# A change to a kernel

A Trainium2 kernel in Tile. Each change is traced through the code before it is run; then its result is given, and at the end why.

## The inputs

From the reference program:

~~~python
D_MODEL = 1024
BATCH = 1
SEQ = 256
DEPTH = 2
HEAD_DIM = 64
N_Q_HEADS = 8
N_KV_HEADS = 2
Q_PER_KV = N_Q_HEADS // N_KV_HEADS
ATTN_WIDTH = N_Q_HEADS * HEAD_DIM
KV_WIDTH = N_KV_HEADS * HEAD_DIM
N_BRANCH = 3
SSM_WIDTH = D_MODEL - ATTN_WIDTH
SSM_GROUP = 16
N_SSM_GROUPS = SSM_WIDTH // SSM_GROUP
SSM_STATE = 64
MIX_WIDTH = ATTN_WIDTH + SSM_WIDTH
PROJ_WIDTH = ATTN_WIDTH + 6 * KV_WIDTH + N_BRANCH * N_Q_HEADS + SSM_WIDTH
CMP_LEN = 32
CMP_STRIDE = 16
SLC_LEN = 64
N_SEL = 16
WINDOW = 512
Q_BLOCK = 128
DT_MIN = 1e-3
DT_MAX = 1e-1
D_FF = 2816
N_EXPERTS = 8
TOP_K = 2
N_DENSE = (DEPTH + 1) // 2
N_MOE = DEPTH // 2
DEEPNORM_ALPHA = (2.0 * DEPTH) ** 0.25
DEEPNORM_BETA = (8.0 * DEPTH) ** -0.25
LN_EPS = 1e-5
RMS_EPS = 1e-6
kernel_name = 'hybrid_nsa_s5_moe_deepnorm_block'
~~~

The reference program's inputs, by name, type and shape:

~~~text
x: float32 [1, 256, 1024]
c: float32 [1, 1024]
w_in: float32 [2, 1024, 1816]
cmp_pos_k: float32 [2, 32, 64]
cmp_pos_v: float32 [2, 32, 64]
cmp_w1_k: float32 [2, 32, 64, 64]
cmp_w2_k: float32 [2, 64, 64]
cmp_w1_v: float32 [2, 32, 64, 64]
cmp_w2_v: float32 [2, 64, 64]
ssm_a_re: float32 [2, 32, 64]
ssm_a_im: float32 [2, 32, 64]
ssm_log_dt: float32 [2, 32]
ssm_b_re: float32 [2, 32, 64, 16]
ssm_b_im: float32 [2, 32, 64, 16]
ssm_c_re: float32 [2, 32, 16, 64]
ssm_c_im: float32 [2, 32, 16, 64]
ssm_d: float32 [2, 32, 16]
ssm_w_glu: float32 [2, 512, 512]
norm_attn: float32 [2, 512]
norm_ssm: float32 [2, 512]
w_out: float32 [2, 1024, 1024]
ada_w: float32 [2, 1024, 6144]
ada_b: float32 [2, 6144]
ln_g: float32 [2, 2, 1024]
ln_b: float32 [2, 2, 1024]
ffn_w_gate: float32 [1, 1024, 2816]
ffn_w_up: float32 [1, 1024, 2816]
ffn_w_down: float32 [1, 2816, 1024]
moe_router: float32 [1, 1024, 8]
moe_w_gate: float32 [1, 8, 1024, 2816]
moe_w_up: float32 [1, 8, 1024, 2816]
moe_w_down: float32 [1, 8, 2816, 1024]
~~~

## The kernel

This version passes the check below. Parts that the changes do not touch are left out, as marked.

~~~python
import math
from contextlib import ExitStack
import concourse.bass as bass
import concourse.tile as tile
from concourse import mybir
from concourse.masks import make_identity
F32 = mybir.dt.float32
F32R = mybir.dt.float32r
BF = mybir.dt.bfloat16
I32 = mybir.dt.int32
U32 = mybir.dt.uint32
AF = mybir.ActivationFunctionType
OP = mybir.AluOpType
# ... lines 14 to 16 left out
KT = 8
SEQ = 256
NT = 2
DEPTH = 2
ALPHA = (2.0 * DEPTH) ** 0.25
D_FF = 2816
NB = D_FF // 256
NEXP = 8
LN_EPS = 1e-5
RMS_EPS = 1e-6
NEG = -1.0e30
# ... lines 28 to 37 stand in the diff
TAPS = {}
class Trunk:
    def __init__(self, tc, ctx, io):
        self.tc, self.nc, self.ctx, self.io = tc, tc.nc, ctx, io
        self.cp = ctx.enter_context(tc.tile_pool(name="const", bufs=1))
        self.rawp = ctx.enter_context(tc.tile_pool(name="raw", bufs=4))
        self.act = ctx.enter_context(tc.tile_pool(name="act", bufs=1))
        self.ps = ctx.enter_context(tc.tile_pool(name="ps", bufs=1, space=PSUM))
# ... lines 46 to 49 left out
    def bank(self, tag="B"):
        return self.ps.tile([128, 512], F32, tag=tag, name="bank" + tag, bufs={"A": 2, "B": 3, "C": 2, "D": 1}[tag])
# ... lines 52 to 63 left out
    def split(self, src, dst_view=None, m=512, into=None):
        nc = self.nc
        H, L = into or (self.mx.tile([128, self.wide], F32R, tag=n, name=n, bufs=self.nhl)[:, :m] for n in "HL")
        if dst_view is None and len(src.shape) == 3:
# ... lines 68 to 70 left out
        nc.scalar.activation(Hv, src, AF.Copy)
# ... lines 72 to 78 left out
    def consts(self):
        nc, cp = self.nc, self.cp
        self.ident = cp.tile([128, 128], F32, name="ident")
        make_identity(nc, self.ident)
        self.identb = cp.tile([128, 128], BF, name="identb")
        nc.vector.tensor_copy(self.identb, self.ident)
        self.ones = cp.tile([128, 128], F32, name="ones")
        nc.vector.memset(self.ones, 1.0)
        self.mhalf = cp.tile([128, 1], F32, name="mhalf")
        nc.vector.memset(self.mhalf, -0.5)
        stage = self.mx.tile([128, 8, 128], F32, tag="qT", name="stage", bufs=1)
        self.stage = stage
        zz = stage[:, 6, :]
        nc.vector.memset(zz, 0.0)
        cm = stage[:, 7, :]
        nc.gpsimd.affine_select(out=cm, in_=zz, compare_op=OP.is_ge, fill=NEG,
                                base=0, pattern=[[-1, 128]], channel_multiplier=1)
        self.cmask = cp.tile([128, 2, 128], BF, name="cmask")
        for i in range(2):
            nc.vector.tensor_copy(self.cmask[:, i, :], cm)
        self.kmask = cp.tile([128, NT, 16], F32, name="kmask")
        for tt in range(NT):
            nc.gpsimd.affine_select(out=self.kmask[:, tt, :], in_=zz[:, 0:16], compare_op=OP.is_ge,
                                    fill=NEG, base=128 * tt - 31, pattern=[[-16, 16]],
                                    channel_multiplier=1)
        self.bm = cp.tile([128, 8], F32, name="bm")
        nc.vector.tensor_reduce(self.bm, self.ident.rearrange("p (h n) -> p h n", h=8),
                                axis=AX.X, op=OP.add)
    def params(self):
        nc, cp, io = self.nc, self.cp, self.io
        self.mod = [cp.tile([128, 48], F32, name=f"mod{l}") for l in range(DEPTH)]
# ... lines 110 to 114 left out
        first = self.ada_unit(0, 0, 0)
        ldt = cp.tile([16, 2, 2], F32, name="ldt")
# ... lines 117 to 121 left out
        self.early = [first, self.ada_unit(0, 0, 1)]
# ... lines 123 to 132 left out
        self.mod = [cp.tile([128, 48], F32, name=f"mod{l}") for l in range(DEPTH)]
        pt = self.bank("C")
        nc.tensor.transpose(pt[:, :8], stc, self.ident[:8, :8])
        cc = cp.tile([128, 8], F32, name="cc")
        nc.vector.tensor_copy(cc, pt[:, :8])
        th = cp.tile([128, 8], F32, name="cth")
        nc.scalar.activation(th, cc, AF.Tanh, scale=0.5)
        nc.vector.tensor_scalar(th, th, 0.5, 0.5, op0=OP.mult, op1=OP.add)
        self.cpad = cp.tile([128, 8, 32], F32, name="cpad")
        nc.vector.memset(self.cpad, 0.0)
        nc.vector.tensor_mul(self.cpad[:, :, 0], cc, th)
        pt = self.bank("C")
        nc.tensor.transpose(pt[:, :96], stb, self.ident[:96, :96])
        self.adab = cp.tile([128, 96], F32, name="adab")
        nc.vector.tensor_copy(self.adab, pt[:, :96])
        v = self.adab.rearrange("p (l a s k) -> p l a s k", l=2, a=2, s=3)
        for l in range(DEPTH):
            nc.vector.tensor_scalar(v[:, l, :, 1:3, :], v[:, l, :, 1:3, :], 1.0, None, op0=OP.add)
        yield
        self.par = cp.tile([128, 3, DEPTH, 16], F32, name="par")
        for l in range(DEPTH):
            nc.vector.tensor_copy(stg[0:16, l].rearrange("q (e p) -> q e p", e=2),
                                  ldt[:, l].unsqueeze(2).to_broadcast([16, 2, 64]))
            pt = self.bank("C")
# ... lines 157 to 163 left out
        for l in range(DEPTH):
            pt = self.bank("C")
            nc.tensor.transpose(pt[:, :92], stg[:92, l], self.ident[:92, :92])
            pc = cp.tile([128, 44], F32, name=f"pcol{l}")
            nc.vector.tensor_copy(pc, pt[:, 48:92])
            nc.vector.tensor_scalar(pc[:, 36:40], pc[:, 36:40], 0.25, None, op0=OP.mult)
            self.pcol.append(pc)
        pt = self.bank("C")
        nc.tensor.transpose(pt[:, :64], stn, self.ident[:64, :64])
        self.lnc = cp.tile([128, 2, 4, 8], F32, name="lnc")
# ... lines 174 to 178 left out
    def ada(self, l, ds, early=()):
        nc = self.nc
        pt = self.bank("D")
        for k in range(KT):
            t = early[k] if k < len(early) else self.ada_unit(l, ds, k)
            for q in range(4):
                nc.tensor.matmul(pt[32 * q:32 * q + 32, :], self.cpad[:, k, :], t[:, 512 * q:512 * q + 512],
                                 start=(k == 0), stop=(k == KT - 1))
            yield
        sb = self.mx.tile([128, 512], F32, tag="asb", name="asb", bufs=1)
        nc.scalar.activation(sb, pt, AF.Copy)
# ... lines 190 to 196 left out
    def ada_v(self, l, units):
        nc = self.nc
        for u in units:
            t = self.raw().rearrange("p (k n) -> p k n", k=KT)
            nc.sync.dma_start(t, self.io["ada_w"][l][:, 256 * u:256 * u + 256].rearrange("(k p) n -> p k n", p=128))
            acc = self.mx.tile([128, 256], F32, tag="asb", name="acc", bufs=1)
            for k in range(KT):
                c = self.cpad[:, k, 0:1]
                if k == 0:
                    nc.vector.tensor_scalar(acc, t[:, k], c, None, op0=OP.mult)
                else:
                    nc.vector.scalar_tensor_tensor(acc, t[:, k], c, acc, op0=OP.mult, op1=OP.add)
            pt = self.bank("D")
            for i in range(2):
                nc.tensor.matmul(pt[:, i:i + 1], acc[:, 128 * i:128 * i + 128], self.ones[:, 0:1], start=True, stop=True)
            c = slice(2 * u, 2 * u + 2)
            nc.vector.tensor_add(self.mod[l][:, c], pt[:, 0:2], self.adab[:, 48 * l + 2 * u:48 * l + 2 * u + 2])
            yield
    def gate_row(self, l, i, g=None):
        nc = self.nc
        g = self.act.tile([128, D], F32, tag="grow", name="grow") if g is None else g
        for hf in range(2):
            pt = self.bank("D")
            for q in range(4):
                col = 24 * i + 16 + 4 * hf + q
# ... lines 222 to 224 left out
            nc.scalar.activation(g[:, 512 * hf:512 * hf + 512], pt, AF.Copy)
        return g
    def ab_cols(self, l, i):
# ... lines 228 to 233 left out
        A = self.act.tile([128, 8], F32, tag="colA", name="colA", bufs=2)
        B = self.act.tile([128, 8], F32, tag="colB", name="colB", bufs=2)
        nc.vector.tensor_mul(A, self.lnc[:, 0, n, :], sc)
        nc.vector.tensor_mul(B, self.lnc[:, 1, n, :], sc)
        nc.vector.tensor_add(B, B, sh)
        return A, B
    def modulate(self, z, A, B, keep=None):
        nc = self.nc
        if keep is None:
            HL = self.act.tile([128, 2, KT, SEQ], F32R, tag="hHL", name="hHL")
            H, L = HL[:, 0], HL[:, 1]
        for k2 in range(KT // 2):
# ... lines 246 to 250 left out
            if keep is None:
                h = self.t2([128, 2, SEQ])
            else:
                h = keep[:, 2 * k2:2 * k2 + 2, :]
            for a in range(2):
                k = 2 * k2 + a
                src = pt[:, 256 * a:256 * a + 256]
                if a == 0:
                    nc.scalar.activation(h[:, a, :], src, AF.Identity, bias=B[:, k:k + 1], scale=A[:, k:k + 1])
                else:
                    nc.vector.tensor_scalar(h[:, a, :], src, A[:, k:k + 1], B[:, k:k + 1], op0=OP.mult, op1=OP.add)
            if keep is None:
                Hv = H[:, 2 * k2:2 * k2 + 2, :]
                nc.scalar.activation(Hv, h, AF.Copy)
                nc.vector.tensor_sub(L[:, 2 * k2:2 * k2 + 2, :], h, Hv.bitcast(F32))
        return None if keep is not None else (H, L)
    def ln_rows(self, l, i, t=None):
        nc = self.nc
        t = self.raw() if t is None else t
# ... lines 270 to 273 left out
    def residual_norm(self, x, banks, grow, tt):
        nc = self.nc
        st = self.act.tile([128, 2, 6], F32, tag="st", name="st", bufs=2)
        for hf in range(2):
            xs = x[:, tt, 512 * hf:512 * hf + 512]
            t = self.t2([128, 512])
            nc.vector.tensor_mul(t, banks[hf], grow[:, 512 * hf:512 * hf + 512])
            nc.vector.scalar_tensor_tensor(xs, xs, ALPHA, t, op0=OP.mult, op1=OP.add)
            nc.vector.bn_stats(st[:, hf, :], xs)
        self.normalize(x[:, tt, :], st)
    def moments(self, st):
        nc = self.nc
        mv = self.act.tile([128, 2], F32, tag="mv", name="mv", bufs=2)
        nc.vector.bn_aggr(mv, st)
# ... lines 288 to 292 left out
    def normalize(self, xs, st):
        mean, rs = self.moments(st)
# ... lines 295 to 297 left out
        for tt in range(NT):
            nc.gpsimd.tensor_mul(x[:, tt, :], x[:, tt, :], g)
            nc.gpsimd.tensor_add(x[:, tt, :], x[:, tt, :], b)
    def open_mix(self, mx):
        nc = self.nc
        self.mx = mx
# ... lines 304 to 314 left out
        self.kz = mx.tile([128, 2, 2, SEQ], F32, name="kz")
    def clear_mix(self):
        for t in (self.CAr, self.CAi, self.Tp):
            t = t.rearrange("p q d x -> p q (d x)") if len(t.shape) == 4 else t
            self.nc.scalar.activation(t, self.ones[:, 0:1].unsqueeze(2).to_broadcast(list(t.shape)), AF.Copy, scale=0.0)
        for t in (self.Dk, self.kcz, self.kcs, self.kz):
            self.nc.gpsimd.memset(t, 0.0)
    def t2(self, shape, dt=F32):
        return self.mx.tile(shape, dt, tag="t2", name="t2", bufs=self.nt2)
    def e2(self, shape, dt=F32):
        return self.mx.tile(shape, dt, tag="e2", name="e2", bufs=2)
# ... lines 326 to 339 left out
    def ssm_small(self):
        nc, cp = self.nc, self.cp
        v = nc.vector
        tmp = [self.mx.tile([128, 224], F32, tag="t2", name="t2", bufs=5) for _ in range(5)]
        ld, ar, ai = (self.par[:, m].rearrange("p l q -> p (l q)") for m in range(3))
        self.pw = self.mx.tile([128, 2, 5, 32], F32, name="pw")
# ... lines 346 to 423 left out
        return self.mx.tile(shape, F32, tag="sl", name="sl", bufs=3)
# ... lines 425 to 433 left out
    def ssm_tables(self, l, b, c, tag):
# ... lines 435 to 437 left out
        pt = self.bank(tag)
# ... lines 439 to 456 left out
        for gi in range(4):
# ... lines 458 to 491 left out
            for a in range(2):
                pw = self.bank(tag)
# ... lines 494 to 511 left out
        for hf, e in enumerate((self.nc.gpsimd, self.nc.vector)):
# ... lines 513 to 551 left out
    def ssm_scan(self, l, uT):
        nc, mx = self.nc, self.mx
        v, g = nc.vector, nc.gpsimd
        mm = nc.tensor.matmul
        U = mx.tile([128, 16, 64], F32, tag="U", name="U", bufs=1)
# ... lines 557 to 681 left out
        self.nc.scalar.activation(H, src, AF.Identity, scale=col)
        self.nc.vector.scalar_tensor_tensor(L, src, col, H.bitcast(F32), op0=OP.mult, op1=OP.subtract)
# ... lines 684 to 696 left out
        nc, mx = self.nc, self.mx
# ... lines 698 to 741 left out
    def cmp_probs(self, qT, gates):
        nc, mx = self.nc, self.mx
        v = nc.vector
        pt = self.bank("A")
        for j in range(4):
            nc.tensor.matmul(pt[32 * j:32 * j + 32, :256], self.kcz, qT[:, j, :], start=True, stop=True)
        st = mx.tile([128, SEQ], F32, tag="cs", name="cst", bufs=2)
        v.tensor_copy(st, pt[:, :256])
        pt = self.bank("A")
        for tt in range(NT):
# ... lines 752 to 765 left out
        for tt in range(NT):
# ... lines 767 to 769 left out
        pt = self.bank("A")
        for tt in range(NT):
# ... lines 772 to 775 left out
    def attention(self, l, qT, vs, gates, pc, vb, oH, oL):
        nc, mx = self.nc, self.mx
# ... lines 778 to 780 left out
        for tt in range(NT):
            nk = 128 * (tt + 1)
            ts = slice(128 * tt, 128 * tt + 128)
            O = self.bank("A").rearrange("p (j q) -> p j q", j=4)
            for kv in range(2):
# ... lines 786 to 789 left out
                for j in range(4):
                    sp = self.bank().rearrange("p (b n) -> p b n", b=2)[:, :, :nk]
                    mm(sp, qT[:, j, ts], self.kz[:, kv, :, :nk], start=True, stop=False)
                    mm(sp[:, :, nk - 128:], self.identb, self.cmask, start=False, stop=True)
# ... lines 794 to 805 left out
                for b in range(2):
                    for kt in range(tt + 1):
# ... lines 808 to 814 left out
                        else:
                            nc.scalar.activation(ptS, pt, AF.Copy)
                        mm(ov.rearrange("p j q -> p (j q)"), vs[:, kt, b, 64 * kv:64 * kv + 64], ptS,
                           start=(b == 0 and kt == 0), stop=False)
                for j in range(4):
                    mm(ov[:, j, :], vb[:, 2 * j + kv, :], pc[:, ts], start=False, stop=(j == 3))
            sq = self.t2([128, 4, 128])
# ... lines 822 to 824 left out
            rs.append(self.rms_scale(ss[:, 0:1]))
            for j in range(4):
                self.scaled_split(oH[:, j, ts], oL[:, j, ts], O[:, j, :], self.pcol[l][:, 32 + j:33 + j])
        return rs
    def mixer(self, l, x, after=None):
        nc, mx, io = self.nc, self.mx, self.io
        v = nc.vector
        w_in = io["w_in"][l].rearrange("(k p) n -> p k n", p=128)
        A, B = self.ab_cols(l, 0)
        hH, hL = self.modulate(x, A, B)
# ... lines 835 to 839 left out
        done = [0]
        def ada(n):
            while done[0] < n:
                next(todo)
                done[0] += 1
            if n == 16:
                next(todo, None)
# ... lines 847 to 850 left out
        uT = mx.tile([128, 4, SEQ], F32, tag="uT", name="uT", bufs=1)
        for i in range(2):
            t = unit(1304 + 256 * i)
            pt = self.proj_T(t, hH, hL)
            nc.scalar.activation(uT[:, 2 * i:2 * i + 2, :].rearrange("p a t -> p (a t)"), pt, AF.Copy)
# ... lines 856 to 862 left out
        for xi, n in enumerate(("cmp_w1_k", "cmp_w1_v")):
# ... lines 864 to 875 left out
        nc.scalar.activation(self.kz[0:64, 0], kb[0:64], AF.Copy)
# ... lines 877 to 882 left out
        vbk = [self.bank() for _ in range(NT)]
        for k2 in range(4):
            H, L = self.split(t[:, 2 * k2:2 * k2 + 2, :])
            for a in range(2):
                k = 2 * k2 + a
                for tt in range(NT):
                    ts = slice(128 * tt, 128 * tt + 128)
                    self.mm3(vbk[tt][:, :256], hH[:, k, ts], hL[:, k, ts], H[:, 256 * a:256 * a + 256],
                             L[:, 256 * a:256 * a + 256], k == 0, k == KT - 1)
        for tt in range(NT):
            nc.scalar.activation(vs[:, tt].rearrange("p b d -> p (b d)"), vbk[tt][:, :256], AF.Copy)
        t = mx.tile([128, KT, 24], F32, tag="wg", name="wg", bufs=1)
        nc.gpsimd.dma_start(t, w_in[:, :, 1280:1304])
        H, L = self.split(t, lambda z: z.rearrange("p (k n) -> p k n", k=KT), KT * 24)
        gp = self.bank()
        for k in range(KT):
            self.mm3(gp[:24, :256], H[:, 24 * k:24 * k + 24], L[:, 24 * k:24 * k + 24], hH[:, k, :], hL[:, k, :],
                     k == 0, k == KT - 1)
        gT = mx.tile([24, SEQ], F32, tag="gT", name="gT", bufs=1)
        v.tensor_copy(gT, gp[:24, :256])
        gp = self.bank()
        for tt in range(NT):
# ... lines 905 to 910 left out
        qT = mx.tile([128, 4, SEQ], F32, tag="qT", name="qT", bufs=1)
        wq = w_in[:, :, 0:512].rearrange("p k (e j d) -> p k e (j d)", e=2, j=4)
        for i in range(2):
# ... lines 914 to 917 left out
            nc.scalar.activation(qT[:, 2 * i:2 * i + 2, :].rearrange("p a t -> p (a t)"), pt, AF.Copy, scale=0.125)
        ada(11)
        wgl = self.load_kn(io["ssm_w_glu"][l], 4, 512)
        oHL = self.act.tile([128, 2, KT, SEQ], F32R, tag="hHL", name="oHL")
# ... lines 922 to 930 left out
        for hf in range(2):
            c = slice(512 * hf, 512 * hf + 512)
            t = self.raw().rearrange("p (k n) -> p k n", k=4)
            nc.sync.dma_start(t, w[512:1024, c].rearrange("(k p) n -> p k n", p=128))
            bk = self.out_proj(t, oH[:, 4:8], oL[:, 4:8], "C")
            for tt in range(NT):
                y = self.t2([128, 512])
# ... lines 938 to 940 left out
        st = [self.act.tile([128, 2, 6], F32, tag="st", name="st", bufs=2) for _ in range(NT)]
        for hf in range(2):
            c = slice(512 * hf, 512 * hf + 512)
# ... lines 944 to 946 left out
            bk = self.out_proj(t, oH[:, 0:4], oL[:, 0:4], "AC"[hf], hf == 1)
            for tt in range(NT):
                y = self.t2([128, 512])
                v.scalar_tensor_tensor(y, bk[tt], rs_a[tt], grow[:, c], op0=OP.mult, op1=OP.mult)
                v.tensor_add(x[:, tt, c], x[:, tt, c], y)
                v.bn_stats(st[tt][:, hf, :], x[:, tt, c])
        for tt in range(NT):
            self.normalize(x[:, tt, :], st[tt])
    def out_proj(self, t, oH, oL, tag, last=False):
        bk = [self.bank(tag) for _ in range(NT)]
        order = [(k, tt) for k in range(4) for tt in range(NT)]
        if last:
            order.sort(key=lambda z: z[1])
        hl = {}
        for k, tt in order:
            if k not in hl:
                hl[k] = self.split(t[:, k, :])
            ts = slice(128 * tt, 128 * tt + 128)
            self.mm3(bk[tt], oH[:, k, ts], oL[:, k, ts], *hl[k], k == 0, k == 3)
        return bk
    def ffn(self, l, x, fillers, after):
        nc, io = self.nc, self.io
        A, B = self.ab_cols(l, 1)
        hH, hL = self.modulate(x, A, B)
        after()
        wg, wu, wd = (io[n][l // 2] for n in ("ffn_w_gate", "ffn_w_up", "ffn_w_down"))
        bk = [[self.bank("A") for _ in range(2)], [self.bank("C") for _ in range(2)]]
        def up(b):
            out = []
            for w in (wg, wu):
                t = self.raw().rearrange("p (k n) -> p k n", k=8)
                nc.sync.dma_start(t, w[:, 256 * b:256 * b + 256].rearrange("(k p) n -> p k n", p=128))
                out.append(self.proj_T(t, hH, hL))
            s = self.t2([128, 512])
            nc.scalar.activation(s, out[0], AF.Silu)
            nc.vector.tensor_mul(s, s, out[1])
            aa = self.mx.tile([128, 2, 2, SEQ], F32R, tag="uT" if b % 2 else "U", name="aHL", bufs=1)
            aH, aL = aa[:, 0], aa[:, 1]
            nc.scalar.activation(aH.rearrange("p a t -> p (a t)"), s, AF.Copy)
            nc.vector.tensor_sub(aL.rearrange("p a t -> p (a t)"), s, aH.bitcast(F32).rearrange("p a t -> p (a t)"))
            return aH, aL
        def down(b, a_):
            aH, aL = a_
            t = self.raw().rearrange("p (k n) -> p k n", k=2)
            nc.sync.dma_start(t, wd[256 * b:256 * b + 256, :].rearrange("(k p) n -> p k n", p=128))
            order = [(i, tt, hf) for i in range(2) for tt in range(NT) for hf in range(2)]
            if b == NB - 1:
                order.sort(key=lambda z: (z[1], z[2], z[0]))
            hl = {}
            for i, tt, hf in order:
                if (i, hf) not in hl:
                    hl[i, hf] = self.split(t[:, i, 512 * hf:512 * hf + 512])
                ts = slice(128 * tt, 128 * tt + 128)
                self.mm3(bk[tt][hf], aH[:, i, ts], aL[:, i, ts], *hl[i, hf],
                         b == 0 and i == 0, b == NB - 1 and i == 1)
        prev = None
        for b in range(NB):
            cur = up(b)
            if prev is not None:
                down(b - 1, prev)
            prev = cur
            fillers(b)
        down(NB - 1, prev)
        return bk
    def open_moe(self, mo):
        self.mx = mo
        self.nt2 = 2
        self.wide, self.nhl = 1024, NHL
        self.unit = 0
# ... lines 1016 to 1024 stand in the diff
        nc.gpsimd.iota(self.iota, pattern=[[1, 256]], base=0, channel_multiplier=0,
                       allow_small_or_imprecise_dtypes=True)
        self.onesb = cp.tile([128, 128], BF, name="onesb")
        nc.vector.memset(self.onesb, 1.0)
        self.tri = cp.tile([128, 128], BF, name="tri")
        nc.gpsimd.affine_select(out=self.tri, in_=self.onesb, compare_op=OP.is_gt, fill=0.0,
                                base=0, pattern=[[1, 128]], channel_multiplier=-1)
        self.rw = cp.tile([128, KT, 8], F32, name="rw")
        nc.gpsimd.dma_start(self.rw, self.io["moe_router"][0].rearrange("(k p) e -> p k e", p=128))
        self.half2 = cp.tile([128, 64], F32, name="half2")
# ... lines 1035 to 1041 stand in the diff
        v = nc.vector
        def small(shape, name, dt=F32):
            return mx.tile(shape, dt, tag=name, name=name, bufs=1)
        A, B = self.ab_cols(l, 1)
        h = mx.tile([128, KT, SEQ], F32, tag="xH", name="h32", bufs=1)
        self.modulate(x, A, B, keep=h)
        pt = self.bank()
        for k in range(KT):
            for tt in range(NT):
                nc.tensor.matmul(pt[:, 8 * tt:8 * tt + 8], h[:, k, 128 * tt:128 * tt + 128], self.rw[:, k, :],
                                 start=(k == 0 and tt == 0), stop=(k == KT - 1 and tt == NT - 1))
# ... lines 1053 to 1059 left out
        for tt in range(NT):
# ... lines 1061 to 1067 left out
        M = small([128, NT, 8], "M", BF)
        v.tensor_add(M, eq[:, 0], eq[:, 1])
        pt = self.bank()
        for tt in range(NT):
            nc.tensor.matmul(pt[:, 16:24], self.onesb, M[:, tt, :], start=(tt == 0), stop=(tt == 1))
        for tt in range(NT):
# ... lines 1074 to 1095 left out
        v.tensor_tensor(ok, sk.unsqueeze(1).to_broadcast([128, npl, 8]), self.caps, op=OP.is_le)
        fit = small([128, npl], "fit")
        v.tensor_reduce(fit, ok, axis=AX.X, op=OP.min)
        plan = small([128, 1], "plan")
        v.memset(plan, float(npl))
        for i in range(npl - 1, -1, -1):
            d = small([128, 1], "pland")
            v.tensor_scalar(d, plan, -1.0, float(i), op0=OP.mult, op1=OP.add)
            v.scalar_tensor_tensor(plan, d, fit[:, i:i + 1], plan, op0=OP.mult, op1=OP.add)
        self.plan = small([128, 1], "plani", U32)
        v.tensor_copy(self.plan, plan)
# ... lines 1107 to 1133 left out
    def moe_up_unit(self, w, b):
        t = self.moe_raw().rearrange("p (k n) -> p k n", k=8)
        self.nc.sync.dma_start(t, w[:, :, 256 * b:256 * b + 256].rearrange("o (k p) n -> p (o k) n", p=128))
        return t
    def moe_down_unit(self, w, b):
        t = self.moe_raw().rearrange("p (k n) -> p k n", k=2)
        self.nc.sync.dma_start(t, w[:, 256 * b:256 * b + 256, :].rearrange("o (k p) n -> p (o k) n", p=128))
        return t
    def weights(self, e):
        return [self.io[n][0, bass.ds(e, 1)] for n in ("moe_w_gate", "moe_w_up", "moe_w_down")]
    def prefetch(self, n):
        wg, wu, _ = self.weights(0)
        for i in range(len(self.ready), len(self.ready) + n):
            self.ready["gu"[i % 2], i // 2] = self.moe_up_unit((wg, wu)[i % 2], i // 2)
    def gather(self, wanted, xH, xL, out, pos=None):
        nc, mx = self.nc, self.mx
# ... lines 1150 to 1152 left out
        tiles = []
        for place, o, w, ch in wanted:
            col = [self.pos[:, tt, place:place + 1] if pos is None else pos[tt] for tt in range(NT)]
            for tt in range(NT):
                self.sel = v.tensor_scalar(sel[:, tt, n:n + w], self.iota[:, o:o + w], col[tt], None, op0=OP.is_equal)
            tiles.append((n, w, ch))
# ... lines 1159 to 1163 left out
        for k2 in range(KT // 2):
# ... lines 1165 to 1174 left out
            h = self.t2([128, 2, 256])
            for a in range(2):
                k = 2 * k2 + a
                src = pt[:, 256 * a:256 * a + n]
                A, B = self.mA[:, k:k + 1], self.mB[:, k:k + 1]
                if a and pos is not None:
                    v.tensor_scalar(h[:, a, 0:n], src, A, B, op0=OP.mult, op1=OP.add)
                else:
                    nc.scalar.activation(h[:, a, 0:n], src, AF.Identity, bias=B, scale=A)
            ks = slice(2 * k2, 2 * k2 + 2)
            for s, w, ch in tiles:
                c = self.chunks[ch[0]]
                Hv = c[:, ks, 0:w]
                Lv = self.chunks[ch[1]][:, ks, :] if w == 128 else c[:, ks, 64:128]
                nc.scalar.activation(Hv, h[:, :, s:s + w], AF.Copy)
                v.tensor_sub(Lv, h[:, :, s:s + w], Hv.bitcast(F32))
        yield
        for s, w, ch in tiles:
            pt = self.bank()
            for tt in range(NT):
                for r in range(128 // w):
                    nc.tensor.matmul(pt[w * r:w * r + w, 128 * tt:128 * tt + 128],
                                     sel[:, tt, s:s + w].bitcast(F32), self.ident, start=True, stop=True)
            t = mx.tile([128, SEQ], F32R, tag="selT", name="selT", bufs=7)
            nc.scalar.activation(t, pt[:, :256], AF.Copy)
            out.append((w, ch, t))
    def up_split(self, r, pre=None):
        n = self.wide // 256
        if pre:
# ... lines 1204 to 1212 stand in the diff
                k = n * i0 + a
                c = slice(256 * a, 256 * a + 256)
                for (w, ch, _), g in zip(tiles, gu):
                    for i in range(2):
                        o = g[:, 256 * i:256 * i + 256]
                        st, sp = k == 0 and i == 0, k == KT - 1 and i == 1
                        x1 = self.chunks[ch[0]][:, k, :]
                        mm(o, x1, hl[i][0][:, c], start=st, stop=False)
                        mm(o, x1, hl[i][1][:, c], start=False, stop=sp and w == 64)
                    if w == 128:
                        for i in range(2):
                            mm(g[:, 256 * i:256 * i + 256], self.chunks[ch[1]][:, k, :], hl[i][0][:, c],
                               start=False, stop=k == KT - 1 and i == 1)
        return gu
    def glu(self, tiles, gu, ab):
        nc = self.nc
        v = nc.vector
        for n, ((w, _, _), g) in enumerate(zip(tiles, gu)):
            if w == 128:
                t = ab[n][:, 0:256]
                nc.scalar.activation(t, g[:, 0:256], AF.Silu)
                v.tensor_mul(t, t, g[:, 256:512])
            else:
                t = ab[n][:, 0:128]
                gs = self.t2([128, 512])
                nc.scalar.activation(gs, g, AF.Copy)
                pt = self.bank("D")
                for i in range(4):
                    nc.tensor.matmul(pt[:, 64 * i:64 * i + 64], gs[:, 128 * i:128 * i + 128], self.half2,
                                     start=(i == 0), stop=(i == 3))
                nc.scalar.activation(t, pt[:, 0:128], AF.Silu)
                v.tensor_mul(t, t, pt[:, 128:256])
    def turn(self, tiles, ab):
# ... lines 1246 to 1252 stand in the diff
                    nc.tensor.transpose(pt[:, 128 * i:128 * i + 128], ab[n][:, 128 * i:128 * i + 128], self.ident)
                src = pt[:, :256].rearrange("p (i n) -> p i n", i=2)
# ... lines 1255 to 1261 stand in the diff
        return out
    def down(self, tiles, aa, t, Y, first, last):
        mm = self.nc.tensor.matmul
        for i in range(2):
            if self.wide == 1024:
                H, L = self.split(t[:, i, :], m=D)
            for hf in range(2):
                if self.wide == 1024:
                    wH, wL = H[:, 512 * hf:512 * hf + 512], L[:, 512 * hf:512 * hf + 512]
                else:
                    wH, wL = self.split(t[:, i, 512 * hf:512 * hf + 512])
                st, sp = first and i == 0, last and i == 1
                for (w, _, _), a, y in zip(tiles, aa, Y):
                    a1 = a[:, i, 0:128]
                    mm(y[hf], a1, wH, start=st, stop=False)
                    mm(y[hf], a1, wL, start=False, stop=sp and w == 64)
                    if w == 128:
                        mm(y[hf], a[:, i, 128:256], wH, start=False, stop=sp)
    def scatter(self, place, tiles, Y, acc, first, end=None):
        nc, mx = self.nc, self.mx
        v = nc.vector
        last = len(tiles) - 1
        for hf in range(2):
            c = slice(512 * hf, 512 * hf + 512)
            pts = [self.bank() for _ in range(NT)]
            for n, ((w, _, sT), y) in enumerate(zip(tiles, Y)):
                yy = mx.tile([128, 2, 512], F32R, tag="yy", name="yy", bufs=1)
                nc.scalar.activation(yy[:, 0], y[hf], AF.Copy)
                v.tensor_sub(yy[:, 1], y[hf], yy[:, 0].bitcast(F32))
                for tt in range(NT):
                    for i in range(2):
                        nc.tensor.matmul(pts[tt], sT[:, 128 * tt:128 * tt + 128], yy[:, i],
                                         start=(n == 0 and i == 0), stop=(n == last and i == 1))
            for tt in range(NT):
                gc = self.gate[:, tt, place:place + 1]
                if end is not None:
                    gr, st = end
                    t = self.t2([128, 512])
                    v.scalar_tensor_tensor(t, pts[tt], gc, gr[:, c], op0=OP.mult, op1=OP.mult)
                    v.tensor_add(acc[:, tt, c], acc[:, tt, c], t)
                    v.bn_stats(st[tt][:, hf, :], acc[:, tt, c])
                elif first:
                    v.tensor_scalar(acc[:, tt, c], pts[tt], gc, None, op0=OP.mult)
                else:
                    v.scalar_tensor_tensor(acc[:, tt, c], pts[tt], gc, acc[:, tt, c], op0=OP.mult, op1=OP.add)
    def experts(self, plan, who, xH, xL, got, acc, pre, aside, settle, end):
# ... lines 1308 to 1314 stand in the diff
                batches.append([])
            batches[-1] += cut(place, cap)
        batches = [b for b in batches if b]
        tiles = {p0: list(got)}
        waiting = []
        def start(force=False):
            if waiting or not batches:
                return
            need = sum(w // 64 for _, _, w in batches[0])
            if need > len(free):
                assert not force
                return
            batch = [(p, o, w, [free.pop(0) for _ in range(w // 64)]) for p, o, w in batches.pop(0)]
            out = []
            waiting.append((self.gather(batch, xH, xL, out), batch, out))
        def step(whole=False):
            while waiting:
                it, batch, out = waiting[0]
                if next(it, 0) == 0:
                    waiting.pop()
                    for (p, _, _, _), t in zip(batch, out):
# ... lines 1336 to 1406 stand in the diff
        g, bb = self.ln_rows(l, 0, self.moe_raw())
        xg = self.moe_raw().rearrange("p (t d) -> p t d", t=NT)
        self.ready = {}
        self.prefetch(len(self.ring) - 2)
        for tt, e in enumerate((v, p)):
# ... lines 1412 to 1414 left out
        next(route)
# ... lines 1416 to 1418 left out
        for tt, e in enumerate((v, p)):
            nc.scalar.activation(xH[:, tt], xg[:, tt], AF.Copy)
            e.tensor_sub(xL[:, tt], xg[:, tt], xH[:, tt].bitcast(F32))
        self.prefetch(2)
        got = []
        first = self.gather([(7, 0, 128, (0, 1))], xH, xL, got, [self.pos_e[:, tt, 0:1] for tt in range(NT)])
        next(first)
        next(route)
# ... lines 1427 to 1433 stand in the diff
        st = [self.act.tile([128, 2, 6], F32, tag="st", name="st", bufs=2) for _ in range(NT)]
        plan = nc.values_load(self.plan[0:1, 0:1], min_val=0, max_val=len(PLANS) - 1)
        who = [nc.values_load(self.order[0:1, r:r + 1], engines=[mybir.EngineType.SP], min_val=0, max_val=7)
               for r in range(7)] + [0]
        def settle():
            for tt in range(NT):
                v.tensor_mul(acc[:, tt], acc[:, tt], gr)
                for z in (xH, xL):
                    v.scalar_tensor_tensor(acc[:, tt], z[:, tt].bitcast(F32), ALPHA, acc[:, tt], op0=OP.mult, op1=OP.add)
        unit = self.unit
        for a in tc.Switch(plan, len(PLANS)):
            self.unit = unit
            self.experts(PLANS[a], who, xH, xL, got, acc, pre, lambda: self.gate_row(l, 1, gr), settle, (gr, st))
            g, bb = self.ln_rows(l, 1, self.moe_raw())
        self.tap("acc", acc)
        for tt in range(NT):
            mean, rs = self.moments(st[tt])
            for hf in range(2):
                c = slice(512 * hf, 512 * hf + 512)
# ... lines 1453 to 1456 left out
    def run(self, out):
        nc, tc, io = self.nc, self.tc, self.io
        v = nc.vector
        with tc.tile_pool(name="mix", bufs=1) as mx:
# ... lines 1461 to 1463 left out
            next(params)
            x = self.act.tile([128, NT, D], F32, tag="x", name="x")
            for i, _ in enumerate(self.ada(0, 0, self.early)):
                if i == 2:
                    nc.sync.dma_start(x, io["x"][0].rearrange("(a p) d -> p a d", p=128))
            next(params)
            self.ssm_small()
            def tables():
                self.clear_mix()
                for _ in self.ssm_tables(0, *self.bc, "C"):
                    pass
                for _ in params:
# ... lines 1476 to 1487 left out
            def fill(bk):
                if 2 <= bk < 10:
                    next(ada1, None)
                if bk == NB - 2:
                    grow.append(self.gate_row(0, 1))
                if bk == 0:
                    self.bc = self.ssm_load(1, nc.sync.dma_start, nc.sync.dma_start)
                if bk >= 0:
                    next(tables1, None)
            y = self.ffn(0, x, fill, lambda: self.gain_bias(x, g, bb))
            gr = grow[0]
            g, bb = self.ln_rows(0, 1)
            for tt in range(NT):
                self.residual_norm(x, y[tt], gr, tt)
# ... lines 1502 to 1504 left out
        with tc.tile_pool(name="moe", bufs=1) as mo:
            self.open_moe(mo)
            self.moe(1, x, out)
def body(tc, *args):
    io = dict(zip(_INS, args))
# ... lines 1510 to 1516 left out
def kernel(**inputs):
# ... lines 1518 to 1524 left out
    for name in _INS:
        a = _np.ascontiguousarray(inputs[name])
        arrays[f"in_{name}_dram"] = a
        args.append(nc.dram_tensor(f"in_{name}_dram", a.shape, _mybir.dt.from_np(a.dtype), kind="ExternalInput").ap())
    for i, (shape, dtype) in enumerate(_OUTS):
        dt = _mybir.dt.from_np(_np.dtype(dtype))
        args.append(nc.dram_tensor(f"out_{i}_dram", shape, dt, kind="ExternalOutput").ap())
# ... lines 1532 to 1535 left out
~~~

## The check

Each version is built for the chip and then run in the instruction-level simulator with its race detector on. The run must end, and the outputs must be finite and agree with the reference within bounds. A version can fail by a data race, a semaphore race, a deadlock, NaN or inf, wrong values, a read of memory that it has not written, or a refusal by the build. The simulator fills memory that was never written with NaN and refuses most reads of bytes that still belong to an earlier tile. Tile gives a tile its slot at its first write; tiles of one tag take their slots in the order in which the code first writes them, while other ready work may be reordered; a deadlock over slots is found when the kernel is built.

## Change 1, to the kernel above

~~~diff
--- before.py
+++ after.py
@@ -28,10 +28,14 @@
 GELU_C = math.sqrt(2.0 / math.pi)
 MAGIC = 12582912.0
 PLANS = [
-    [(7, 128), (6, 64), (0, 192), (5, 64), (1, 192), (4, 64), (2, 128), (3, 64)],
-    [(7, 128), (0, 128), (1, 128), (2, 128), (3, 128), (4, 128), (5, 128), (6, 128)],
-    [(7, 256), (6, 64), (0, 192), (5, 64), (1, 128), (4, 64), (2, 64), (3, 64)],
-    [(7, 256), (0, 256), (1, 256), (2, 192), (3, 128), (4, 128), (5, 128), (6, 128)],
+    [([(7, 128)], []), ([(6, 64)], [7]), ([(0, 192), (5, 64)], [6]), ([(4, 64)], [0, 5]),
+     ([(1, 192), (3, 64)], [4]), ([(2, 128)], [1, 3]), ([], [2])],
+    [([(7, 128)], []), ([(0, 128)], [7]), ([(1, 128)], [0]), ([(2, 128)], [1]), ([(3, 128)], [2]),
+     ([(4, 128)], [3]), ([(5, 128)], [4]), ([(6, 128)], [5]), ([], [6])],
+    [([(7, 256)], [7]), ([(6, 64)], []), ([(0, 192), (5, 64)], [6]), ([(4, 64)], [0, 5]),
+     ([(1, 128), (3, 64)], [4]), ([(2, 64)], [1, 3]), ([], [2])],
+    [([(7, 256)], [7]), ([(0, 256)], [0]), ([(1, 256)], [1]), ([(2, 192)], []), ([(3, 128)], [2]),
+     ([(4, 128)], [3]), ([(5, 128)], [4]), ([(6, 128)], [5]), ([], [6])],
 ]
 RING = 3
 NHL = 5
@@ -1016,9 +1020,9 @@
         self.ring = [self.raw() for _ in range(4)]
         self.ring += [mo.tile([128, 2048], F32, name="ring%d" % i) for i in range(RING)]
         c = self.act.tile([128, 4, KT, 128], F32R, tag="hHL", name="xg")
-        d = mo.tile([128, 3, KT, 128], F32R, name="xg2")
-        self.chunks = [c[:, i] for i in range(4)] + [d[:, i] for i in range(3)]
-        self.abuf = [mo.tile([128, 384], F32, name="ab%d" % i) for i in range(NB)]
+        d = mo.tile([128, 2, KT, 128], F32R, name="xg2")
+        self.chunks = [c[:, i] for i in range(4)] + [d[:, i] for i in range(2)]
+        self.abuf = [mo.tile([128, 512], F32, name="ab%d" % i) for i in range(NB)]
     def moe_consts(self):
         nc, cp = self.nc, self.cp
         self.iota = cp.tile([128, 256], F32, name="iota")
@@ -1035,7 +1039,7 @@
         nc.vector.tensor_add(self.half2, self.ident[:, 0:64], self.ident[:, 64:128])
         self.caps = cp.tile([128, len(PLANS) - 1, 8], F32, name="caps")
         for i, plan in enumerate(PLANS[:-1]):
-            for place, cap in plan:
+            for place, cap in (item for ups, _ in plan for item in ups):
                 nc.vector.memset(self.caps[:, i, place:place + 1], 8.0 * cap + 7.5)
     def route(self, x, l):
         nc, mx = self.nc, self.mx
@@ -1204,9 +1208,9 @@
             yield pre
         for k0 in range(n if pre else 0, KT, n):
             yield [self.split(t[:, k0:k0 + n, :], m=self.wide) for t in r]
-    def up(self, tiles, r):
+    def up(self, tiles, r, tag="B"):
         mm = self.nc.tensor.matmul
-        gu = [self.bank() for _ in tiles]
+        gu = [self.bank(tag) for _ in tiles]
         n = self.wide // 256
         for i0, hl in enumerate(r):
             for a in range(n):
@@ -1246,7 +1250,8 @@
         nc = self.nc
         out = []
         for n, (w, _, _) in enumerate(tiles):
-            aa = self.mx.tile([128, 2, 256], F32R, tag="eHL", name="eHL", bufs=3)
+            tag = "eHL" if w == 128 else "eHLs"
+            aa = self.mx.tile([128, 2, 2 * w], F32R, tag=tag, name=tag, bufs=3 if w == 128 else 4)
             if w == 128:
                 pt = self.bank("D")
                 for i in range(2):
@@ -1255,7 +1260,7 @@
                 av = aa.rearrange("p i (r n) -> p r i n", r=2)
             else:
                 src = ab[n][:, 0:128].rearrange("p (i n) -> p i n", i=2)
-                av = aa[:, :, 0:128].rearrange("p i (r n) -> p r i n", r=2)
+                av = aa.rearrange("p i (r n) -> p r i n", r=2)
             nc.scalar.activation(av[:, 0], src, AF.Copy)
             nc.vector.tensor_sub(av[:, 1], src, av[:, 0].bitcast(F32))
             out.append(aa)
@@ -1308,7 +1313,9 @@
         def cut(place, cap):
             return [(place, o, 128 if cap - o >= 128 else 64) for o in range(0, cap, 128)]
         free = [i for i in range(len(self.chunks)) if i not in got[0][1]]
-        (p0, cap0), rest = plan[0], plan[1:]
+        items = [item for ups, _ in plan for item in ups]
+        caps = dict(items)
+        (p0, cap0), rest = items[0], items[1:]
         batches = [[p for p in cut(p0, cap0)[1:]]]
         for place, cap in rest:
             if sum(w for _, _, w in batches[-1]) + cap > 256:
@@ -1336,71 +1343,74 @@
                         tiles.setdefault(p, []).append(t)
                 if not whole:
                     return
-        def complete(i):
-            while len(tiles.get(plan[i][0], [])) < len(cut(*plan[i])):
+        def complete(place):
+            while len(tiles.get(place, [])) < len(cut(place, caps[place])):
                 start(True)
                 step(True)
-        def banks(ts):
-            return [[self.bank("AC"[n]) for _ in range(2)] for n in range(len(ts))]
-        def up(b, w, ts, ready):
-            r = [ready[k, b] if (k, b) in ready else self.moe_up_unit(ww, b) for k, ww in zip("gu", w)]
-            return lambda: self.up(ts, self.up_split(r, pre if ready and b == 0 and plan[0][1] == 128 else None))
-        def both(cur, prev, ready, first, end=None):
-            if prev is not None:
-                pplace, ptiles, pw = prev
-                Y = banks(ptiles)
+        where = {}
+        def room(place, downs):
+            n = sum(2 * w for _, _, w in cut(place, caps[place]))
+            held = [(a, a + m) for q, (a, m) in where.items() if q not in downs]
+            a = next(a for a in range(0, 513 - n, 128) if all(a + n <= lo or a >= hi for lo, hi in held))
+            where[place] = (a, n)
+        def parts(place, b):
+            a, out = where[place][0], []
+            for w, _, _ in tiles[place]:
+                out.append(self.abuf[b][:, a:a + 2 * w])
+                a += 2 * w
+            return out
+        def turned(places, b):
+            return {q: self.turn(tiles[q], old[q][b]) for q in places}
+        done = 0
+        old = {}
+        for i, (ups, downs) in enumerate(plan):
+            if not ups:
+                settle()
+            for place, _ in ups:
+                complete(place)
+            start()
+            ups = [place for place, _ in ups]
+            before = [q for q in downs if q not in ups]
+            for place in ups:
+                room(place, before)
+                old[place] = [parts(place, b) for b in range(NB)]
+            for q in before:
+                del where[q]
+            w = {q: self.weights(who[q]) for q in ups + before}
+            tags = iter("ACB")
+            Y = {q: [[self.bank(tag) for _ in range(2)] for _, tag in zip(tiles[q], tags)] for q in downs}
+            free_tags = list(tags)
+            nxt = {}
             for b in range(NB):
-                if cur is not None:
-                    _, ctiles, w = cur
-                    upb = up(b, w, ctiles, ready)
-                if prev is not None:
-                    d = self.moe_down_unit(pw[2], b)
-                    aa = self.turn(ptiles, [self.abuf[b][:, 256 * n:] for n in range(len(ptiles))])
-                if cur is not None:
-                    gu = upb()
-                if prev is not None:
-                    self.down(ptiles, aa, d, Y, b == 0, b == NB - 1)
-                if cur is not None:
-                    self.glu(ctiles, gu, [self.abuf[b][:, 256 * n:] for n in range(len(ctiles))])
+                cur = turned(before, 0) if b == 0 else nxt
+                nxt = {}
+                for n, q in enumerate(ups):
+                    r = [self.ready[k, b] if i == 0 and (k, b) in self.ready else self.moe_up_unit(ww, b)
+                         for k, ww in zip("gu", w[q])]
+                    gu = self.up(tiles[q], self.up_split(r, pre if i == 0 and b == 0 and caps[q] == 128 else None),
+                                 "C" if n and "C" in free_tags else "B")
+                    self.glu(tiles[q], gu, old[q][b])
+                    if n == 0 and b < NB - 1:
+                        nxt = turned(before, b + 1)
+                for q in downs:
+                    d = self.moe_down_unit(w[q][2], b)
+                    aa = cur[q] if q in cur else self.turn(tiles[q], old[q][b])
+                    self.down(tiles[q], aa, d, Y[q], b == 0, b == NB - 1)
+                if not ups and b < NB - 1:
+                    nxt = turned(before, b + 1)
                 if b:
                     step()
-            if prev is not None:
-                self.scatter(pplace, ptiles, Y, acc, first, end)
-        def alone(cur, ready, first):
-            place, ctiles, w = cur
-            Y = banks(ctiles)
-            for b in range(NB):
-                upb = up(b, w, ctiles, ready)
-                ab = [self.abuf[(b + n) % NB] for n in range(len(ctiles))]
-                self.glu(ctiles, upb(), ab)
-                d = self.moe_down_unit(w[2], b)
-                self.down(ctiles, self.turn(ctiles, ab), d, Y, b == 0, b == NB - 1)
-            self.scatter(place, ctiles, Y, acc, first)
-        prev = None
-        done = 0
-        for i, (place, cap) in enumerate(plan):
-            complete(i)
-            start()
-            cur = (place, tiles[place], self.weights(who[place]))
-            ready = self.ready if i == 0 else {}
-            if cap > 192:
-                if prev is not None:
-                    both(None, prev, {}, done == 0)
-                    done += 1
-                alone(cur, ready, done == 0)
+            for n, q in enumerate(reversed(downs)):
+                self.scatter(q, tiles[q], Y[q], acc, done == 0, None if ups else end)
                 done += 1
-                prev = None
-            else:
-                both(cur, prev, ready, done == 0)
-                done += prev is not None
-                prev = cur
             step(True)
-            for _, ch, _ in cur[1]:
-                free.extend(ch)
+            for q in ups:
+                for _, ch, _ in tiles[q]:
+                    free.extend(ch)
+                if q in downs:
+                    del where[q]
             if i == 2:
                 aside()
-        settle()
-        both(None, prev, {}, False, end)
     def moe(self, l, x, out):
         nc, mx, tc = self.nc, self.mx, self.tc
         v, p = nc.vector, nc.gpsimd
@@ -1427,7 +1437,7 @@
         for _ in first:
             pass
         with tc.issue_after(self.routed.ins):
-            c = [t.rearrange("p k n -> p (k n)") for t in self.chunks[3:7]]
+            c = [t.rearrange("p k n -> p (k n)") for t in self.chunks[2:6]]
             pre = [self.split(self.ready[k, 0][:, 0:4, :], into=c[2 * i:2 * i + 2]) for i, k in enumerate("gu")]
         acc = x
         gr = self.act.tile([128, D], F32, tag="grow", name="grow")
~~~

### Trace

1. The hunks in order.
 - PLANS: flat (place, cap) lists become phases (ups, downs).
 - open_moe: chunks go from 7 to 6 (`xg2` 3 to 2); each of 11 `abuf` tiles goes from 384 to 512 fp32 columns.
 - caps: iterates over the flattened items.
 - up: takes a PSUM tag.
 - turn: `eHL` (3 slots) for w=128, new tag `eHLs` (4 slots) for w=64.
 - experts: new `items`, `caps`, `complete`, `room`, `parts`, `turned` and one phase loop, replacing `both` and `alone`.
 - moe: `pre` splits into `chunks[2:6]` instead of 3:7.

2. Coverage. Plan 0 ups are 7,6,0,5,4,1,3,2 and its downs 7,6,0,5,4,1,3,2. Plan 1 has 7,0..6 for both. Plan 2 matches plan 0's order, and plan 3 has 7,0..6 for both. Every place goes up once and down once. The capacities equal the old ones, so the `caps` memsets write the same numbers. Last phases have empty ups and one down, so `end` (with bn_stats) runs once, after `settle()`. `aside()` at i == 2 writes `gr` before any plan's last phase (index 6 or 8).

3. Do different cases leave `g, bb` in different ring tiles? After the Switch the last case's views are read. Units per case are 8·(22+11) = 264, less 7 ready ones taken at i == 0, so 257 in each plan. The ring position agrees.

4. Ring overwrite before use? Prefetch leaves g0,u0,g1,u1,g2,u2,g3, and later units rotate over 7 tiles (the rotation line is left out). Plan 2, phase 0: b=0's down takes g0's tile after `up` has read it; b=1's takes u0's; b=3's u3 and down take those of u1 and g2. Elsewhere two units, or one, are loaded and then read at once. Closed.

5. `pre` against the gathers. The first gather uses chunks 0,1; `pre` fills 2..5. In plans 0 and 1 `start()` only creates the generator, and `if b: step()` runs it only from b=1, after `up` at b=0 read `pre`. In plans 2 and 3 `complete(7)` gathers into 2,3 (in plan 2 also into 4) at once, but `caps[q] == 128` is false, so `pre` is unused. Closed.

6. Can `assert not force` fire with 6 chunks?
 - Plan 0 batches: [6,0a,0b] needs 4, [5,4] 2, [1a,1b,3] 4, [2] 2. Phase 0 has 4 free. Phase 1 has {0,1} and starts [5,4]. Phase 2 has one free and waits. After it 5 are free, and phase 3 starts the third. Phase 4 has {0,1} for place 2.
 - Plan 1: [0,1] in phase 0, [2,3] in phase 2, [4,5] in phase 4, [6] in phase 5, each before it is needed.
 - Plan 2: forced [7b,6] needs 3 of 4; [0a,0b,5] 4 of 5; forced [4,1,3] 4 of 6; [2] 1 of 2.
 - Plan 3: forced 2 of 4, 4 of 6, 4 of 6, 3 of 6, 4 of 6; then [5,6] needs 4 of 4 in phase 5.
 No assertion fires.

7. `selT` has 7 slots. Plan 0, phase 3: 0a,0b,5,4 are live and 1a,1b,3 arrive, making 7; the scatters of 0 and 5 follow. Plan 2, phase 3: 0a,0b,5,4,1,3,2 make 7. Plans 1 and 3 stay lower. It fits exactly.

8. `room`. Plan 0: 7 at (0,256); 6 at 0; 0 gives n=384 at a=0, then 5 tries 0,128,256 and gets 384, since `range(0, 385, 128)` includes it. Phase 3 puts 4 at 0; phase 4 repeats 384+128; phase 5 puts 2 at 0. For cap 256, n=512 and `range(0, 1, 128)` gives 0. No StopIteration, and `parts` slices end at 512.

9. A new up shares columns with the place going down. Is `abuf` overwritten before `turn` reads it? At b=0 `cur = turned(before, 0)` precedes the glu. At b, after the first glu, `nxt = turned(before, b + 1)` reads tile b+1; the second up writes tile b only. At b=10 nothing is left to read. In the ups-empty phase nothing overwrites. Closed by the `n == 0` line.

10. `eHL`/`eHLs` slots. The widest case is before=[0,5] in plan 0: cur holds 1 eHL and 2 eHLs, nxt the same, so 2 of 3 and 4 of 4. At the next trip the earlier pair's `down` is already written, so its slots free. An own-phase down with cap 256 uses 2 eHL per trip of 3. The w=64 tile is [2,128], and `a[:, i, 0:128]` is all of it.

11. PSUM. `zip(tiles[q], tags)` takes from the tiles first, so no tag is lost. Plan 0, phase 3: 0a in A, 0b in C, 5 in B. B has 3 banks: 2 hold Y[5], and one serves the single `gu` and the gather. Phase 4: Y[4] in A, up of 1 takes two B, up of 3 takes C. Does any three-tile down phase have a two-tile up? Phases 3 and 5 up only 4 and 2, one tile each.

12. Can scatter deadlock with Y in B? `reversed(downs)` scatters 5 first. pts[0] takes the third B bank. pts[1] needs another: `y[0]` was last read by the activation and `tensor_sub` written before the matmuls, and neither depends on pts[1], so its bank frees. At hf=1 the hf=0 pts are released by the accumulations while y[1] stays, leaving two banks. Closed.

13. Does a gather hold a B bank across a yield while `gu` wants the only one? Lines 1165 to 1174 are left out. The printed `pt` for selT is read in the same iteration, and the printed yield follows the last read of the k2 loop. Nothing shown holds one.

14. The first scatter writes acc (which is x) with `done == 0`. Gathers and `settle` read xH and xL, so nothing needs x later. Each scatter uses its own gate column. The new bank choices keep engines and operand kinds unchanged, and GpSimd gains no PSUM operand.

15. Space: +5632 (abuf), −4096 (chunk), +4096 (eHLs) = +5632 bytes. Main tiles: raw 32768, x 8192, hHL 16384, grow 4096, ring 24576, xg2 8192, abuf 22528, xH and xL 16384, H and L 40960, t2 4096, eHL plus eHLs 10240, selT 7168, yy 4096, sel about 2048 (its line left out): 201728. Printed constants and small act tiles add about 7360, giving 209088. The Trainium skill's SBUF page gives about 208 KiB usable, 212992. Roughly 3900 bytes remain for route's small tiles and unprinted constants. Those whose allocation is printed in route take at most 32 bytes each. The sum is tight, and the left-out lines decide the remainder.

16. Weighing. No printed line breaks order, slots or values. The riskiest new access is the glu write into columns still owned by the outgoing place, closed by `nxt = turned(before, b + 1)` together with the turn at b=0. The next risk is B-bank pressure in scatter, closed by `reversed(downs)` and the early last read of y[0]. The remaining exposure is a space refusal at build. The forecast is a pass.

Verdict before the run: it passes the check (chance of passing: 77 in 100).

### Result

The version deadlocked.

~~~text
DeadlockException: Deadlock detected!
Tile bankB_12020 (needed by I-12029, InstMatmult from kernel.py::1224) is waiting for a slot of tag 'B' of pool 'ps' (bufs=3); all of that tag's slots are held by bankB_11080, bankB_11081, bankB_12011.
Tile selT_12016 (needed by I-12017, InstActivation from kernel.py::1203) is waiting for a slot of tag 'selT' (without tag= or offset=, a tile's tag is its name) of pool 'moe' (bufs=7); all of that tag's slots are held by selT_12002, selT_12009, selT_6921, selT_7572, selT_7579, selT_8550, selT_8557.
Tile H_12143 (needed by I-12145, InstActivation from kernel.py::75) is waiting for a slot of tag 'H' (without tag= or offset=, a tile's tag is its name) of pool 'moe' (bufs=5); all of that tag's slots are held by H_12021, H_12025, H_12045, H_12049, H_12139.
Tile eHLs_12320 (needed by I-12321, InstActivation from kernel.py::1264) is waiting for a slot of tag 'eHLs' (without tag= or offset=, a tile's tag is its name) of pool 'moe' (bufs=4); all of that tag's slots are held by eHLs_12084, eHLs_12087, eHLs_12202, eHLs_12205.
If the tiles on a line above must be live at the same time, raise bufs= for their tag or give some of them another tag.
  line 1542, in kernel: with _tile.TileContext(nc) as tc:
~~~

## Trying a fix

Tag `selT` has 7 slots and needs 8. The message lists holders 7572, 7579, 8550, 8557, 12002 and 12009, which fit plan 0's 0a, 0b, 5, 4, 1a and 1b in phase 3. The seventh, 6921, is very likely place 7's tile in `got`: it is written before `tc.Switch` and read by every case, so no case can release it. Step 7 left it out. `selT_12016`, for place 3, cannot start until 0 or 5 scatters. Its unread bank is very likely `bankB_12011`; with `Y[5]` (11080, 11081) it fills B. The `gu` bank 12020 then waits, and the scatters stand behind it. The H and eHLs waits follow. The regrouped `PLANS` set this off. Plan 2's phase 3 also reaches 8: `got`, 0a, 0b, 5, 4, 1, 3, 2. An eighth slot serves both plans and keeps the phases.

~~~diff
--- before.py
+++ after.py
@@ -1200,5 +1200,5 @@
                     nc.tensor.matmul(pt[w * r:w * r + w, 128 * tt:128 * tt + 128],
                                      sel[:, tt, s:s + w].bitcast(F32), self.ident, start=True, stop=True)
-            t = mx.tile([128, SEQ], F32R, tag="selT", name="selT", bufs=7)
+            t = mx.tile([128, SEQ], F32R, tag="selT", name="selT", bufs=8)
             nc.scalar.activation(t, pt[:, :256], AF.Copy)
             out.append((w, ch, t))
~~~

With 8 slots `selT_12016` can be written, its B bank is read and freed, and `gu` proceeds. Plans 0 and 2 peak at exactly 8; plans 1 and 3 stay lower. The slot costs 1024 bytes per partition, out of the roughly 3900 that step 15 left for unprinted tiles, so a space refusal is the main risk. A second shortage among the B banks could also have been hidden, though the scatter order closes by count. Chance of passing: 74 in 100.

The patched version passed the check.

The run confirms that eight `selT` slots let the build order every case, and that the extra 1024 bytes fit; which plan the simulated inputs took is not shown, and the patched version was not run on a chip. The patch cures the fault for the check. It gives up only that space and keeps all phases and overlaps. Which place each numbered tile serves remains a likely reading.

## Why change 1 failed

A tile made before a Switch and read by every case keeps its slot throughout each case, so it counts at every phase. Before the change plan 0 peaked at exactly seven `selT` tiles: 6, 0a, 0b, 5, 1a, 1b and place 7's. The old order of places and grouping of gathers kept it within `bufs=7`, with no slot to spare.

On a chip. The build stops while the instructions are being ordered, so no program exists and nothing reaches a chip.

The trace in hindsight. Step 7 went wrong. It says "0a,0b,5,4 are live and 1a,1b,3 arrive, making 7" and "It fits exactly", leaving out the tile in `got`. Plan 2's phase 3 was miscounted the same way.

Step 13 then asked whether a gather can keep a B bank, and closed on "The printed `pt` for selT is read in the same iteration". That read is the activation writing `selT`, which needs the missing slot, so the bank stays held. Step 10's count for `eHL` and `eHLs` holds while `up` can proceed.

Step 16 said "No printed line breaks order, slots or values", which is false by the count of `selT`. It ranked the glu write into the outgoing place's columns first, then B-bank pressure in scatter, and left a space refusal as the remaining exposure. The message shows none of the three as the start of the cycle. The patched version passed with 1024 bytes more, so space was not short.

To carry over. When a change reorders phases inside a Switch, count each tag's live tiles at the widest phase and add every tile made before the Switch that any case, or code after the Switch, still uses. A count equal to `bufs` before that addition is a deadlock when the tiles' release lies behind the waiting work.
